# A change to a kernel

A Trainium2 kernel in Tile for eight cores. Each change is traced through the code before it is run; then its result is given, and at the end why.

## The inputs

From the reference program:

~~~python
D_MODEL = 1024
BATCH = 1
SEQ = 4096
DEPTH = 1
D_MIX = D_MODEL
D_POOL = D_MIX // 4
POOL_WINDOWS = (2, 4, 8, 16)
N_POOL_GROUPS = len(POOL_WINDOWS)
POOL_GROUP = D_POOL // N_POOL_GROUPS
D_RWKV = D_MIX - D_POOL
HEAD_SIZE = 64
N_RWKV_HEADS = D_RWKV // HEAD_SIZE
D_DECAY_LORA = 64
D_AAA_LORA = 64
D_GATE_LORA = 128
D_RWKV_IN = 3 * D_RWKV + D_DECAY_LORA + D_AAA_LORA + D_GATE_LORA
D_IN = D_POOL + D_RWKV_IN
N_GROUPS = 4
EXPERTS_PER_GROUP = 8
N_EXPERTS = N_GROUPS * EXPERTS_PER_GROUP
TOP_K = 2
D_EXPERT = D_MODEL // 4
ROW_BLOCK = 128
LN_EPS = 1e-5
LNX_EPS = 64e-5
DEEPNORM_ALPHA = (2.0 * DEPTH) ** 0.25
DEEPNORM_BETA = (8.0 * DEPTH) ** -0.25
kernel_name = "hybrid_pool_rwkv7_hiermoe_deepnorm"
~~~

## The kernel

This version passes the check below. Parts that the changes do not touch are left out, as marked.

~~~python
import math
from concourse import mybir
import concourse.bass as bass
from concourse.bass import IndirectOffsetOnAxis
from concourse.kernels.custom_comms.mesh import tile_mesh_allgather_device, tile_mesh_alltoall_device
from concourse.replica_groups import get_cc_xor_peer_info
F32 = mybir.dt.float32
BF = mybir.dt.bfloat16
I32 = mybir.dt.int32
U32 = mybir.dt.uint32
ALU = mybir.AluOpType
ACT = mybir.ActivationFunctionType
RG = [list(range(8))]
NOSYNC = mybir.DependencyInfo(mybir.DependencyClass.NoSync, mybir.DependencyReason.DATA)
T = 512
NT = 4
HALO = 16
TH = T + HALO
NP = 6
C = 64
NCH = T // C
ALPHA = 2.0 ** 0.25
GD = math.exp(-0.5)
CAP = 208
NB = 13
GS = 2
NBF = 36
LN_EPS = 1e-5
LNX_EPS = 64e-5
BIG = 100000.0
def input_shard_spec():
    return {}
def kernel(tc, ins, outs):
    nc = tc.nc
    V, S, G, PE, SY = nc.vector, nc.scalar, nc.gpsimd, nc.tensor, nc.sync
    x, out = ins["x"], outs[0]
    pid = nc.partition_id()
    snd = nc.dram_tensor("snd", [8 * CAP, 1024], BF)
    rcv = nc.dram_tensor("rcv", [8 * CAP, 1024], BF)
    ret = nc.dram_tensor("ret", [8 * CAP, 1024], BF)
    back = nc.dram_tensor("back", [8 * CAP, 1024], BF)
    def mm(o, l, r, start=True, stop=True):
        PE.matmul(o, lhsT=l, rhs=r, start=start, stop=stop)
    def act(o, i, f, bias=None, scale=None):
        kw = {}
        if bias is not None:
            kw["bias"] = bias
        if scale is not None:
            kw["scale"] = scale
        S.activation(o, i, f, **kw)
    def tt(o, a, b, op, eng=None):
        (eng or V).tensor_tensor(o, a, b, op=op)
    ctx_pools = []
    def pool(name, bufs=1, **kw):
        p = tc.tile_pool(name=name, bufs=bufs, **kw)
        ctx_pools.append(p)
        return p.__enter__()
    cst = pool("cst")
    big = pool("bigp", bufs=1)
    ps = pool("ps", bufs=2, space=bass.MemoryType.PSUM)
    wtp = pool("wtp")
    n_keep = len(ctx_pools)
    BANKS = {"one": 4, "pe": 2, "sc": 2}
    turn = ["one", "sc", "one", "pe", "one", "sc", "one", "pe"]
    def bank(tag):
        return ps.tile([128, 512], F32, tag=tag, bufs=BANKS[tag], name="p1")
    def p1():
        turn.append(turn.pop(0))
        return bank(turn[-1])
    pi = cst.tile([128, 1], I32, name="pi")
    G.iota(pi[:], pattern=[[0, 1]], base=0, channel_multiplier=1)
    pf = cst.tile([128, 1], F32, name="pf")
    V.tensor_copy(pf[:], pi[:])
    ident = cst.tile([128, 128], BF, name="ident")
    G.memset(ident[:], 0.0)
    G.affine_select(ident[:], ident[:], pattern=[[-1, 128]], compare_op=ALU.not_equal, fill=1.0, base=0, channel_multiplier=1)
    idp = cst.tile([128, 64], BF, name="idp")
    V.tensor_copy(idp[0:64, :], ident[0:64, 0:64])
    V.tensor_copy(idp[64:128, :], ident[64:128, 64:128])
    cmat = cst.tile([128, 64], BF, name="cmat")
    V.tensor_scalar(cmat[:], idp[:], -1.0 / 64.0, None, op0=ALU.add)
    bones = cst.tile([128, 128], BF, name="bones")
# ... lines 83 to 85 left out
    bones64 = cst.tile([128, 128], BF, name="bones64")
    V.tensor_scalar(bones64[:], bones[:], 1.0 / 64.0, None, op0=ALU.mult)
    ones = cst.tile([128, 128], BF, name="ones")
    V.memset(ones[:], 1.0)
    ti = cst.tile([128, 64], I32, name="ti")
    G.iota(ti[0:64, :], pattern=[[0, 64]], base=0, channel_multiplier=1)
    G.iota(ti[64:128, :], pattern=[[0, 64]], base=0, channel_multiplier=1)
    si = cst.tile([128, 64], I32, name="si")
    G.iota(si[:], pattern=[[1, 64]], base=0, channel_multiplier=0)
    xo_i = cst.tile([128, 64], I32, name="xo_i")
    tt(xo_i[:], ti[:], si[:], ALU.bitwise_xor)
    xo = cst.tile([128, 64], F32, name="xo")
    V.tensor_copy(xo[:], xo_i[:])
    tf = cst.tile([128, 64], F32, name="tf")
    V.tensor_copy(tf[:], ti[:])
    sf = cst.tile([128, 64], F32, name="sf")
    V.tensor_copy(sf[:], si[:])
    m_up = cst.tile([128, 64], BF, name="m_up")
    tt(m_up[:], tf[:], sf[:], ALU.is_lt)
    m_upi = cst.tile([128, 64], BF, name="m_upi")
    tt(m_upi[:], tf[:], sf[:], ALU.is_le)
    m_lo = cst.tile([128, 64], F32, name="m_lo")
    tt(m_lo[:], tf[:], sf[:], ALU.is_gt)
    m_upn = cst.tile([128, 64], BF, name="m_upn")
    V.tensor_scalar(m_upn[:], m_up[:], -1.0, None, op0=ALU.mult)
    m_upin = cst.tile([128, 64], BF, name="m_upin")
    V.tensor_scalar(m_upin[:], m_upi[:], -1.0, None, op0=ALU.mult)
    idn = cst.tile([128, 64], BF, name="idn")
    V.tensor_scalar(idn[:], idp[:], -1.0, None, op0=ALU.mult)
    lvh = {}
    t1s = [cst.tile([128, 64], F32, name=f"lt{i}") for i in range(2)]
    for b in (1, 2, 4, 8, 16, 32):
        m = cst.tile([128, 256], BF, name=f"lv{b}")
        t1 = t1s[b in (1, 4, 16)]
# ... lines 120 to 126 left out
        th = cst.tile([128, 32], BF, name=f"th{b}")
# ... lines 128 to 130 left out
    m1Th = cst.tile([128, 256], BF, name="m1Th")
# ... lines 132 to 134 left out
    smask = cst.tile([128, T], F32, name="smask")
    V.memset(smask[:], 1.0)
    V.memset(smask[:].rearrange("p (c t) -> p c t", t=C)[:, :, 0:1], 0.0)
    tri = cst.tile([128, 128], BF, name="tri")
    G.memset(tri[:], 1.0)
    G.affine_select(tri[:], tri[:], pattern=[[1, 128]], compare_op=ALU.is_gt, fill=0.0, base=0, channel_multiplier=-1)
    flg8 = cst.tile([128, 8], F32, name="flg8")
    V.memset(flg8[:], 1.0)
    V.memset(flg8[:, 0:1], 0.0)
    flag = cst.tile([128, 1], F32, name="flag")
    V.tensor_copy(flag[:], flg8[:, bass.ds(pid, 1)])
    i8_i = cst.tile([128, 8], I32, name="i8_i")
    G.iota(i8_i[:], pattern=[[1, 8]], base=0, channel_multiplier=0)
    i8 = cst.tile([128, 8], F32, name="i8")
    V.tensor_copy(i8[:], i8_i[:])
    i8m = cst.tile([128, 8], F32, name="i8m")
    V.tensor_scalar(i8m[:], i8[:], -16.0, None, op0=ALU.add)
    on8 = cst.tile([128, 8], F32, name="on8")
    V.memset(on8[:], 1.0)
    vb_i = cst.tile([128, NBF], I32, name="vb_i")
    G.iota(vb_i[:], pattern=[[128, NBF]], base=0, channel_multiplier=1)
    vb = cst.tile([128, NBF], F32, name="vb")
    V.tensor_copy(vb[:], vb_i[:])
    alf = cst.tile([128, 128], F32, name="alf")
    V.tensor_scalar(alf[:], ident[:], ALPHA, None, op0=ALU.mult)
    alh = cst.tile([128, 128], BF, name="alh")
    V.tensor_copy(alh[:], alf[:])
    all_ = cst.tile([128, 128], BF, name="all_")
    tt(all_[:], alf[:], alh[:], ALU.subtract)
    def bc(m, n=NCH):
        return m[:].unsqueeze(1).to_broadcast([128, n, 64])
    up = pool("up", bufs=3)
    wpool = pool("wpool")
    fp = pool("fp", bufs=1)
    xtok_ = [up.tile([128, 2, 1024], BF, name="xtok", tag="Xs", bufs=2) for _ in range(2)]
    for i in range(2):
        SY.dma_start(out=xtok_[i][:], in_=x[0, bass.ds(pid * T + i * 256, 256), :].rearrange("(a p) n -> p a n", p=128))
    xh = up.tile([HALO, 1024], BF, name="xh", tag="W2", bufs=4)
    SY.dma_start(out=xh[:], in_=x[0, bass.ds((pid * T + (4096 - HALO)) % 4096, HALO), :])
    pblk = cst.tile([64, 128], BF, name="pblk")
# ... lines 175 to 180 left out
        S.dma_start(out=pblk[r0:r0 + n, :], in_=src.rearrange("(a b) -> a b", b=128))
# ... lines 182 to 184 left out
    NCHK = 2816 // 256
    wt = [None] * NCHK
    order = [10, 1, 4, 7, 2, 5, 8, 3, 6, 9, 0]
    lw = cst.tile([128, 768], BF, name="lw")
    gup = cst.tile([128, 768], BF, name="gup")
    for n_, j in enumerate(order):
        wt[j] = wtp.tile([128, 8, 256], BF, name="wt", tag="wt", bufs=4)
# ... lines 192 to 196 left out
    def wcol(ft):
        j, o = ft // 2, (ft % 2) * 128
        return lambda k: wt[j][:, k, o:o + 128]
    pwb = cst.tile([128, 2, 128], BF, name="pwb")
# ... lines 201 to 203 left out
        S.dma_start(out=pwb[h0:h0 + 64, g // 2, h0:h0 + 64], in_=ins["pool_w"][0, g])
# ... lines 205 to 207 left out
    prm = cst.tile([128, 64], F32, name="prm")
    V.tensor_copy(prm[:], ptb[:, 0:64])
    omu = cst.tile([128, 20], F32, name="omu")
    V.tensor_scalar(omu[:], prm[:, 0:20], -1.0, 1.0, op0=ALU.mult, op1=ALU.add)
    omka = cst.tile([128, 6], F32, name="omka")
    V.tensor_scalar(omka[:], prm[:, prow["k_a"]:prow["k_a"] + 6], -1.0, 1.0, op0=ALU.mult, op1=ALU.add)
    def par(nm, i):
        return prm[:, prow[nm] + i:prow[nm] + i + 1]
    bonesR = cst.tile([128, NP, 128], BF, name="bonesR")
    for i in range(NP):
        V.tensor_scalar(bonesR[:, i, :], bones[:], par("r_k", i), None, op0=ALU.mult)
    cbias = cst.tile([128, 4], F32, name="cbias")
# ... lines 220 to 223 left out
    xT = wpool.tile([128, 8, TH], BF, name="xT")
# ... lines 225 to 238 left out
    zp = pool("zp", bufs=3)
    def project(ft, pk=None):
        w = wcol(ft)
        pz = [(pk or p1)(), (pk or p1)()]
        for hf in range(2):
            for k in range(8):
                mm(pz[hf][:, 0:264], w(k), xT[:, k, hf * 264:(hf + 1) * 264], start=(k == 0), stop=(k == 7))
        return pz
    def shifted(ft, dst, pk=None):
        pz = project(ft, pk)
        r = ft - 2
        zs = zp.tile([128, TH + 2], BF, name="zs")
        V.memset(zs[:, 0:1], 0.0)
        for hf in range(2):
            o = hf * 264
            act(zs[:, 1 + o:265 + o], pz[hf][:, 0:264], ACT.Copy, scale=prm[:, r:r + 1])
            V.scalar_tensor_tensor(dst[:, o:o + 264], pz[hf][:, 0:264], omu[:, r:r + 1], zs[:, o:o + 264], op0=ALU.mult, op1=ALU.add)
    poolT = big.tile([128, 2, T], BF, name="poolT")
    lz = zp.tile([128, TH], BF, name="lz", tag="lz", bufs=1)
    shifted(20, lz[:])
    lact = wpool.tile([128, T], BF, name="lact")
    sigs = [S.activation(lact[0:64, :], lz[0:64, HALO:], ACT.Tanh)]
    V.tensor_copy(lact[64:128, :], lz[64:128, HALO:])
    gz = zp.tile([128, TH], BF, name="gz", tag="lz", bufs=1)
    shifted(21, gz[:])
    gact = wpool.tile([128, T], BF, name="gact")
    sigs.append(S.activation(gact[:], gz[:, HALO:], ACT.Sigmoid))
    sigw, siga = [], []
    for p_ in range(NP):
# ... lines 268 to 270 left out
        sw = wpool.tile([128, T], BF, name=f"sw{p_}")
# ... lines 272 to 275 left out
        a_ = wpool.tile([128, T], BF, name=f"sa{p_}")
# ... lines 277 to 280 left out
    for i in sigs:
        tc.add_manual_dep(pre.ins, i.ins.name, NOSYNC, reason="the sigmoids use the table set before")
    def exp(o, i, f, **kw):
        i_ = S.activation(o, i, f, **kw)
        tc.add_manual_dep(i_.ins, pre.ins.name, NOSYNC, reason="uses the table set that holds both Exp and Ln")
    RqP = [big.tile([128, T], BF, name=f"RqP{i}") for i in range(NP)]
    Y0 = [big.tile([128, T], BF, name=f"Y0{i}") for i in range(NP)]
    G1 = [big.tile([128, T], BF, name=f"G1{i}") for i in range(NP)]
    G2 = [big.tile([128, T], BF, name=f"G2{i}") for i in range(NP)]
    pay = big.tile([128, NP, 128], BF, name="pay")
    def c3(ap):
        return ap.rearrange("p (c t) -> p c t", t=C)
    HS = (slice(0, 64), slice(64, 128))
    def units(o, l, r, start=True, stop=True):
        for c in range(NCH):
            for hs in HS:
                mm(o(hs, c), l(hs, c), r(hs, c), start=start, stop=stop)
    def us(t, w=64):
        return lambda hs, c: t[hs, c * w:(c + 1) * w]
    def us3(t, lo=0):
        return lambda hs, c: t[hs, c, lo:lo + 64]
    def halfq(q, b, bit):
        return q[:].rearrange("p (m w s) -> p m w s", w=2, s=b)[:, :, bit, :]
    def halfv(t, b, bit):
        return t[:].rearrange("p c (n w s) -> p (c n) w s", w=2, s=b)[:, :, bit, :]
    def cmp3(ap, b):
        return ap[:, 0:256].rearrange("p (m s) -> p m s", s=b)
    def c3x(q):
        return q[:].rearrange("p (c t) -> p c t", t=128)
    class St:
        pass
    def ew(p_, pew):
        s = St()
        def ftile(nm, dt=BF, n=T, bufs=1):
            return fp.tile([128, n], dt, name=nm, tag=nm, bufs=bufs)
# ... lines 316 to 326 left out
        cum = ftile("cum", F32)
        V.tensor_tensor_scan(cum[:], smask[:], sw[:], 0.0, op0=ALU.mult, op1=ALU.add)
        wb = fp.tile([128, NCH, C + 1], BF, name="wb", tag="wb")
# ... lines 330 to 335 left out
        kk = ftile("kk")
# ... lines 337 to 342 left out
        lnf = ftile("lnf", F32)
# ... lines 344 to 380 left out
    def utile(nm, w=64, bufs=2):
        return up.tile([128, NCH, w], BF, name=nm, tag=nm, bufs=bufs)
    def chain(s, p_, g):
        pp = p_ % GS
        def gram(l, r, mask, nm, pool_mask=False, bufs=2):
            q = bank("one")
            units(us(q), us(l), us(r))
            o = utile(nm, bufs=bufs)
            if pool_mask:
                act(o[:], c3(q[:]), ACT.Copy)
                tt(o[:], o[:], bc(mask), ALU.mult, G)
            else:
                tt(o[:], c3(q[:]), bc(mask), ALU.mult)
            return o
        NT_ = gram(s.Bn, s.Kt, m_upn, "NT_")
        q = bank("one")
        units(us(q), us(s.Kt), us(s.Bn))
        N1 = up.tile([128, 256], BF, name="N1", tag="N1", bufs=2)
# ... lines 399 to 404 left out
        P1 = up.tile([128, 256], BF, name="P1", tag="P1", bufs=2)
# ... lines 406 to 409 left out
        RH = utile("RH", 128)
        Vc, Bt, ktk = utile("Vc", bufs=4), utile("Bt", bufs=4), utile("ktk", bufs=4)
        def tokmajor(src, rhs, dst3):
            q = bank("one")
            units(us(q), us(src), lambda hs, c: rhs[hs, :])
            act(dst3, c3(q[:]), ACT.Copy)
        akT = rbT = rkT = None
        for li, b in enumerate((2, 4, 8, 16, 32)):
            X = Xz[b][pp]
# ... lines 419 to 444 left out
            elif li == 3:
                q = bank("one")
                units(us(q), us3(akT), us3(Vc))
                act(RH[:, :, 64:128], c3(q[:]), ACT.Copy)
            yield
        W2 = utile("W2", 128, 4)
        for hf in range(2):
            q = bank("one")
            qv = c3x(q)
            for c in range(4):
                for hs in HS:
                    mm(qv[hs, c, :], Pm[hs, hf * 4 + c, :], RH[hs, hf * 4 + c, :])
            act(W2[:, hf * 4:hf * 4 + 4, :], qv, ACT.Copy)
        yield
        q = bank("one")
        for c in range(NCH):
            for hs in HS:
                o = q[hs, c * 64:(c + 1) * 64]
                mm(o, idp[hs, :], idp[hs, :], start=True, stop=False)
                mm(o, W2[hs, c, 0:64], Bt[hs, c, :], start=False, stop=True)
        GT = utile("GT", bufs=4)
        act(GT[:], c3(q[:]), ACT.Copy)
        yield
        q = bank("one")
        for c in range(NCH):
            for hs in HS:
                o = q[hs, c * 64:(c + 1) * 64]
                mm(o, idp[hs, :], s.Rt[hs, c * 64:(c + 1) * 64], start=True, stop=False)
                mm(o, W2[hs, c, 0:64], rbT[hs, c, :], start=False, stop=True)
        Rq = up.tile([128, T], BF, name="Rq", tag="Rq", bufs=4)
        act(Rq[:], q[:], ACT.Copy)
        s.W2, s.GT, s.Bt, s.ktk, s.Vc, s.Rq, s.rbT, s.rkT = W2, GT, Bt, ktk, Vc, Rq, rbT, rkT
        yield
    def state_chain(ss, g):
        Xs = up.tile([128, NCH + 1, GS, 128], BF, name="Xs", tag="Xs", bufs=2)
        G.tensor_copy(Xs[:, 0, :, 0:64], bc(idp, GS))
        G.memset(Xs[:, 0, :, 64:128], 0.0)
        for c in range(NCH):
            q = bank("sc")
            qv = q[:, 0:GS * 128].rearrange("p (a n) -> p a n", n=128)
            for pp in range(GS):
                s = ss[pp]
                for hs in HS:
                    mm(qv[hs, pp, 64:128], s.Bt[hs, c, :], s.W2[hs, c, 64:128], start=True, stop=False)
                    mm(qv[hs, pp, 64:128], s.ktk[hs, c, :], s.Vc[hs, c, :], start=False, stop=False)
                    mm(qv[hs, pp, 64:128], s.GT[hs, c, :], Xs[hs, c, pp, 64:128], start=False, stop=True)
                    mm(qv[hs, pp, 0:64], s.GT[hs, c, :], Xs[hs, c, pp, 0:64])
            tt(Xs[:, c + 1, :, :], qv, dCg[g][:, :, c:c + 1].to_broadcast([128, GS, 128]), ALU.mult)
            yield
        for pp in range(GS):
            s = ss[pp]
            p_ = g * GS + pp
            q = bank("sc")
            units(us(q), lambda hs, c: Xs[hs, c, pp, 0:64], us(s.Rq))
            act(RqP[p_][:], q[:], ACT.Copy)
            yield
            q = bank("sc")
            for c in range(NCH):
                for hs in HS:
                    o = q[hs, c * 64:(c + 1) * 64]
                    mm(o, s.W2[hs, c, 64:128], s.rbT[hs, c, :], start=True, stop=False)
                    mm(o, s.Vc[hs, c, :], s.rkT[hs, c, :], start=False, stop=False)
                    mm(o, Xs[hs, c, pp, 64:128], s.Rq[hs, c * 64:(c + 1) * 64], start=False, stop=True)
            act(Y0[p_][:], q[:], ACT.Copy)
            yield
        q = bank("sc")
        for pp in range(GS):
            for hs in HS:
                mm(q[hs, pp * 64:(pp + 1) * 64], Xs[hs, NCH, pp, 0:64], idp[hs, :])
        act(pay[:, g * GS:g * GS + GS, 0:64], q[:, 0:GS * 64].rearrange("p (a n) -> p a n", n=64), ACT.Copy)
        G.tensor_copy(pay[:, g * GS:g * GS + GS, 64:128], Xs[:, NCH, :, 64:128])
    NEB = 4
    NG = NP // GS
    dCg = [fp.tile([128, GS, NCH], F32, name=f"dCg{g}") for g in range(NG)]
    Xz = {}
    for b in (2, 4, 8, 16, 32):
        Xz[b] = [up.tile([128, NCH, 64], BF, name=f"X{b}_{i}", bufs=1) for i in range(GS)]
        for i in range(GS):
            G.tensor_copy(Xz[b][i][:], bc(idp))
    def lockstep(gens):
        out_ = [None] * len(gens)
        live = list(range(len(gens)))
        while live:
            for i in list(live):
                try:
                    v = next(gens[i])
                    out_[i] = v if v is not None else out_[i]
                except StopIteration:
                    live.remove(i)
        return out_
    zt = wpool.tile([128, 1024], BF, name="zt")
    G.memset(zt[:], 0.0)
    def ew_group(g, res):
        for i in range(GS):
            for v in ew(g * GS + i, p1 if g == 0 else (lambda: bank("pe"))):
                yield
            res.append(v)
    def chain_group(g, ss):
        gens = [chain(ss[i], g * GS + i, g) for i in range(GS)]
        while gens:
            for q_ in list(gens):
                if next(q_, 1) == 1:
                    gens.remove(q_)
            yield
    def trace(*streams):
        live = [[g_, n, 0.0] for g_, n in streams]
        while live:
            for st in list(live):
                st[2] += st[1]
                while st[2] >= 1:
                    st[2] -= 1
                    if next(st[0], 1) == 1:
                        live.remove(st)
                        break
    def zero_fill():
        V.tensor_scalar(zt[:, 0:1], RqP[1][:, 0:1], 0.0, None, op0=ALU.mult)
        for buf in (snd, ret):
            bv = buf[:].rearrange("(r p) n -> p r n", p=128)
            SY.dma_start(out=bv, in_=zt[:].unsqueeze(1).to_broadcast([128, 8 * CAP // 128, 1024]))
        yield
    s0, s1, s2 = [], [], []
    trace((ew_group(0, s0), 1))
    trace((chain_group(0, s0), 1), (ew_group(1, s1), 1.3))
    trace((state_chain(s0, 0), 1), (chain_group(1, s1), 1), (ew_group(2, s2), 1.3))
    trace((state_chain(s1, 1), 1), (chain_group(2, s2), 1), (zero_fill(), 1))
    trace((state_chain(s2, 2), 1))
    winv = cst.tile([128, 2, 16], F32, name="winv")
    wfull = cst.tile([128, 2], F32, name="wfull")
    for g in range(4):
        V.memset(wfull[(g % 2) * 64:(g % 2) * 64 + 64, g // 2:g // 2 + 1], 1.0 / (2 << g))
    cnt_i = cst.tile([128, 16], I32, name="cnt_i")
    G.iota(cnt_i[:], pattern=[[1, 16]], base=1, channel_multiplier=0)
    cntf = cst.tile([128, 16], F32, name="cntf")
    V.tensor_copy(cntf[:], cnt_i[:])
    cinv = cst.tile([128, 16], F32, name="cinv")
    V.reciprocal(cinv[:], cntf[:])
    dinv = cst.tile([128, 16], F32, name="dinv")
    omf = cst.tile([128, 1], F32, name="omf")
    V.tensor_scalar(omf[:], flag[:], -1.0, 1.0, op0=ALU.mult, op1=ALU.add)
    for j in range(2):
        V.tensor_scalar(dinv[:], cinv[:], wfull[:, j:j + 1], wfull[:, j:j + 1], op0=ALU.max, op1=ALU.subtract)
        V.tensor_scalar(winv[:, j, :], dinv[:], omf[:], wfull[:, j:j + 1], op0=ALU.mult, op1=ALU.add)
    for j in range(2):
        pz = project(j)
        z0 = fp.tile([128, TH], F32, name="pz0", tag="cum")
        for hf in range(2):
            act(z0[:, hf * 264:(hf + 1) * 264], pz[hf][:, 0:264], ACT.Copy)
        s2 = fp.tile([128, TH], F32, name="ps2", tag="ps2")
        tt(s2[:, 1:], z0[:, 1:], z0[:, :TH - 1], ALU.add, G)
        dm = fp.tile([128, T], F32, name="dm", tag="lnf")
        hA, hB = slice(0, 64), slice(64, 128)
        s4 = fp.tile([128, TH], F32, name="ps4", tag="ps4")
        if j == 0:
            tt(s4[hB, 3:], s2[hB, 3:], s2[hB, 1:TH - 2], ALU.add, G)
            G.tensor_copy(s4[hA, HALO:], s2[hA, HALO:])
            fin_sum = s4
        else:
            tt(s4[:, 3:], s2[:, 3:], s2[:, 1:TH - 2], ALU.add, G)
            s8 = zp.tile([128, TH], F32, name="ps8", bufs=1)
            tt(s8[:, 7:], s4[:, 7:], s4[:, 3:TH - 4], ALU.add, G)
            fin_sum = s2
            tt(s2[hB, 15:], s8[hB, 15:], s8[hB, 7:TH - 8], ALU.add, G)
            G.tensor_copy(s2[hA, HALO:], s8[hA, HALO:])
        V.tensor_scalar(dm[:], fin_sum[:, HALO:], wfull[:, j:j + 1], None, op0=ALU.mult)
        tt(dm[:, 0:16], fin_sum[:, HALO:2 * HALO], winv[:, j, :], ALU.mult)
        db = fp.tile([128, T], BF, name="db", tag="kk")
        tt(db[:], dm[:], z0[:, HALO:], ALU.subtract)
        q = p1()
        mm(q[:], pwb[:, j, :], db[:])
        act(poolT[:, j, :], q[:], ACT.Copy, scale=par("pool_scale", j))
    for pl in reversed(ctx_pools[n_keep:]):
        pl.__exit__(None, None, None)
    del ctx_pools[n_keep:]
    wp2 = pool("wp2", reuse_waits="tile")
    wE = pool("wE", reuse_waits="tile")
    wpo = pool("wpo", reuse_waits="tile")
    fq = pool("fq", bufs=1, reuse_waits="tile")
    rt = wp2.tile([128, 8, 36], BF, name="rt")
    rbias = wp2.tile([128, 36], BF, name="rbias")
    lng = wp2.tile([128, 4, 1024], BF, name="lng")
    h = wp2.tile([128, NT, 1024], BF, name="h")
    wg = wE.tile([128, 4, 8, 512], BF, name="wg")
    wd = wE.tile([128, 4, 2, 1024], BF, name="wd")
    wo_ = []
    for j in range(4):
        w_ = wtp.tile([128, 8, 256], BF, name="wt", tag="wt", bufs=4)
        wv = w_[:].rearrange("p k n -> p (k n)").rearrange("p (k n) -> p k n", n=1024)
        SY.dma_start(out=wv, in_=ins["w_out"][0].rearrange("(k p) n -> p k n", p=128)[:, 2 * j:2 * j + 2, :])
        wo_.append(wv)
    xt2 = wpo.tile([128, NT, 1024], BF, name="xt2")
    rwT = wpo.tile([128, 6, T], BF, name="rwT")
    mixT = [poolT[:, 0, :], poolT[:, 1, :]] + [rwT[:, i, :] for i in range(6)]
    gath = fq.tile([128, 8, NP * 128], BF, name="gath")
    tile_mesh_allgather_device(tc, gath[:], pay[:].rearrange("p a n -> p (a n)"), "R p f -> S p R f", replica_groups=RG)
    g4 = gath[:].rearrange("p r (a n) -> p r a n", n=128)
    G.tensor_copy(xt2[:, :, 0:1], gath[:, 0:4, 0:1])
    G.tensor_copy(lng[:, :, 0:1], gath[:, 0:4, 0:1])
    G.tensor_copy(wg[:, :, 0, 0:512:256], gath[:, 0:4, 0:2])
    G.tensor_copy(wd[:, :, 0, 0:1], gath[:, 0:4, 0:1])
    G.tensor_copy(rt[:, 0, 0:8:4], gath[:, 0, 0:2])
    SY.dma_start(out=xt2[:], in_=x[0, bass.ds(pid * T, T), :].rearrange("(a p) n -> p a n", p=128))
    S.dma_start(out=rt[:, :, 0:4], in_=ins["router_group"][0].rearrange("(k p) n -> p k n", p=128))
    S.dma_start(out=rt[:, :, 4:36], in_=ins["router_expert"][0].rearrange("(k p) n -> p k n", p=128))
    S.dma_start(out=rbias[:, 0:4], in_=ins["router_group_b"][0].partition_broadcast(128))
    S.dma_start(out=rbias[:, 4:36], in_=ins["router_expert_b"][0].partition_broadcast(128))
    for i, nm in enumerate(("ln1_g", "ln1_b", "ln2_g", "ln2_b")):
        S.dma_start(out=lng[:, i, :], in_=ins[nm][0].partition_broadcast(128))
    for xx in range(4):
        e = pid + 8 * xx
        SY.dma_start(out=wg[:, xx, :, 0:256], in_=ins["exp_gate"][0, bass.ds(e, 1)].rearrange("o (k p) n -> p (o k) n", p=128))
        SY.dma_start(out=wg[:, xx, :, 256:512], in_=ins["exp_up"][0, bass.ds(e, 1)].rearrange("o (k p) n -> p (o k) n", p=128))
        SY.dma_start(out=wd[:, xx, :, :], in_=ins["exp_down"][0, bass.ds(e, 1)].rearrange("o (k p) n -> p (o k) n", p=128))
    Sall = fq.tile([128, 8, NP * 64], BF, name="Sall")
    V.memset(Sall[:, 0, :], 0.0)
    V.tensor_copy(Sall[:, 1, :].rearrange("p (a n) -> p a n", n=64), g4[:, 0, :, 64:128])
    for q_ in range(1, 7):
        q = p1()
        for p_ in range(NP):
            for hs in HS:
                mm(q[hs, p_ * 64:(p_ + 1) * 64], g4[hs, q_, p_, 0:64], Sall[hs, q_, p_ * 64:(p_ + 1) * 64])
        tt(Sall[:, q_ + 1, :].rearrange("p (a n) -> p a n", n=64), q[:, 0:384].rearrange("p (a n) -> p a n", n=64),
           g4[:, q_, :, 64:128], ALU.add)
    Sin = fq.tile([128, NP * 64], BF, name="Sin")
    V.tensor_copy(Sin[:], Sall[:, bass.ds(pid, 1), :].rearrange("p o n -> p (o n)"))
    for p_ in range(NP):
        q = p1()
        for hs in HS:
            mm(q[hs, :], Sin[hs, p_ * 64:(p_ + 1) * 64], RqP[p_][hs, :])
        yc = fq.tile([128, T], BF, bufs=3, name="yc", tag="yc")
        tt(yc[:], q[:], Y0[p_][:], ALU.add)
        sq = fq.tile([128, T], BF, bufs=3, name="sq", tag="sq")
        act(sq[:], yc[:], ACT.Square)
        pv = p1()
        mm(pv[:], bones64[:], sq[:])
        rs = fq.tile([128, T], BF, bufs=3, name="rs", tag="rs")
        lv = fq.tile([128, T], F32, bufs=3, name="lv", tag="lv")
        exp(lv[:], pv[:], ACT.Ln, bias=cbias[:, 1:2])
        exp(rs[:], lv[:], ACT.Exp, scale=-0.5)
        t1 = fq.tile([128, T], BF, bufs=3, name="t1", tag="t1")
        tt(t1[:], yc[:], G1[p_][:], ALU.mult)
        tt(t1[:], t1[:], rs[:], ALU.mult)
        tt(mixT[2 + p_], t1[:], G2[p_][:], ALU.add)
    def layernorm(src, dst, gi):
        st = lp.tile([128, 2, 6], F32, name="st")
        for i in range(2):
            V.bn_stats(st[:, i, :], src[i][:])
        mv = lp.tile([128, 2], F32, name="mv")
        V.bn_aggr(mv[:], st[:])
        rs = lp.tile([128, 2], F32, name="rsd")
        exp(rs[:, 0:1], mv[:, 1:2], ACT.Ln, bias=cbias[:, 2:3])
        exp(rs[:, 0:1], rs[:, 0:1], ACT.Exp, scale=-0.5)
        V.scalar_tensor_tensor(rs[:, 1:2], mv[:, 0:1], -1.0, rs[:, 0:1], op0=ALU.mult, op1=ALU.mult)
        t0 = lp.tile([128, 1024], BF, name="lt0")
        for i in range(2):
            act(t0[:, i * 512:(i + 1) * 512], src[i][:], ACT.Identity, scale=rs[:, 0:1], bias=rs[:, 1:2])
        tt(t0[:], t0[:], lng[:, gi, :], ALU.mult)
        tt(dst, t0[:], lng[:, gi + 1, :], ALU.add)
    ctx_pools.pop().__exit__(None, None, None)
    lp = pool("lp", bufs=2, reuse_waits="tile")
    lg = wp2.tile([128, NT, 36], F32, name="lg")
    for a in range(NT):
        q = [p1(), p1()]
        for hf in range(2):
            for k in range(8):
                mm(q[hf][:], mixT[k][:, a * 128:(a + 1) * 128], wo_[k // 2][:, k % 2, hf * 512:(hf + 1) * 512], start=(k == 0), stop=False)
            xs = xt2[:, a, hf * 512:(hf + 1) * 512]
            mm(q[hf][:], alh[:], xs, start=False, stop=False)
            mm(q[hf][:], all_[:], xs, start=False, stop=True)
        layernorm(q, h[:, a, :], 0)
        hT = lp.tile([128, 8, 128], BF, name="hT")
        q = p1()
        qb = q[:].bitcast(BF)
        for k in range(8):
            PE.transpose(qb[:, k * 128:(k + 1) * 128], h[:, a, k * 128:(k + 1) * 128], ident[:])
        act(hT[:].rearrange("p k t -> p (k t)"), qb, ACT.Copy)
        ql = p1()
        for k in range(8):
            mm(ql[:, 0:36], hT[:, k, :], rt[:, k, :], start=(k == 0), stop=(k == 7))
        tt(lg[:, a, :], ql[:, 0:36], rbias[:], ALU.add)
    AX = mybir.AxisListType.X
    def rc(nm, shape, dt=F32):
        return wp2.tile([128] + shape, dt, name=nm)
    def first_onehot(vals, mx, n, nm):
        eq = rc(nm + "e", [NT, n])
        tt(eq[:], vals, mx.to_broadcast([128, NT, n]), ALU.is_equal)
        tt(eq[:], eq[:], i8m[:, 0:n].unsqueeze(1).to_broadcast([128, NT, n]), ALU.mult)
        mn = rc(nm + "m", [NT, 1])
        V.tensor_reduce(mn[:], eq[:], op=ALU.min, axis=AX)
        o = rc(nm + "o", [NT, n])
        tt(o[:], i8m[:, 0:n].unsqueeze(1).to_broadcast([128, NT, n]), mn[:].to_broadcast([128, NT, n]), ALU.is_equal)
        return o
    gl = lg[:, :, 0:4]
    gmx = rc("gmx", [NT, 1])
    V.tensor_reduce(gmx[:], gl, op=ALU.max, axis=AX)
    ge = rc("ge", [NT, 4])
    tt(ge[:], gl, gmx[:].to_broadcast([128, NT, 4]), ALU.subtract)
    exp(ge[:], ge[:], ACT.Exp)
    gmk = first_onehot(gl, gmx[:], 4, "g1")
    el4 = rc("el4", [NT, 4, 8])
    tt(el4[:], lg[:, :, 4:36].rearrange("p a (g e) -> p a g e", e=8), gmk[:].unsqueeze(3).to_broadcast([128, NT, 4, 8]), ALU.mult)
    es = rc("es", [NT, 8])
    tt(el4[:, :, 0:2, :], el4[:, :, 0:2, :], el4[:, :, 2:4, :], ALU.add)
# ... lines 747 to 752 left out
    V.tensor_reduce(em[:, :, 1:2], es2[:], op=ALU.max, axis=AX)
    o8.append(first_onehot(es2[:], em[:, :, 1:2], 8, "o2"))
    oh = rc("oh", [NT, 2, 32])
    for j in range(2):
        tt(oh[:, :, j, :].rearrange("p a (g e) -> p a g e", e=8), gmk[:].unsqueeze(3).to_broadcast([128, NT, 4, 8]),
           o8[j][:].unsqueeze(2).to_broadcast([128, NT, 4, 8]), ALU.mult)
    Ms = rc("Ms", [NT, 32], BF)
    tt(Ms[:], oh[:, :, 0, :], oh[:, :, 1, :], ALU.add)
    gs = rc("gs", [NT, 1])
    V.reduce_sum(gs[:], ge[:], axis=AX)
    ex = rc("ex", [NT, 1])
    tt(ex[:], em[:, :, 1:2], em[:, :, 0:1], ALU.subtract)
    exp(ex[:], ex[:], ACT.Exp)
    den = rc("den", [NT, 1])
    V.scalar_tensor_tensor(den[:], ex[:], 1.0, gs[:], op0=ALU.add, op1=ALU.mult)
    wgt = rc("wgt", [NT, 2])
    V.reciprocal(wgt[:, :, 0:1], den[:])
    tt(wgt[:, :, 1:2], wgt[:, :, 0:1], ex[:], ALU.mult)
    q = p1()
    qp = q[:].rearrange("p (a e) -> p a e", e=32)
    for a in range(NT):
# ... lines 774 to 778 left out
    def scatter(done, buf, rows, src, n):
        i = G.indirect_dma_start(out=buf[:], out_offset=IndirectOffsetOnAxis(ap=rows, axis=0),
                                 in_=src, in_offset=None, bounds_check=n - 1, oob_is_err=False)
        for d in done:
            tc.declare_no_dep(i.ins, d.ins, reason="the scatters write disjoint rows")
        done.append(i)
    cnt = rc("cnt", [32])
    V.tensor_copy(cnt[:], qp[:, 4, :])
    call = rc("call", [8, 32])
    tile_mesh_allgather_device(tc, call[:], cnt[:], "R p f -> S p R f", replica_groups=RG)
    xoff = rc("xoff", [4, 8])
    V.memset(xoff[:, 0, :], 0.0)
# ... lines 791 to 793 left out
    dst = rc("dst", [NT, 32])
    tt(dst[:], qp[:, 0:4, :], xoff[:].rearrange("p x c -> p (x c)").unsqueeze(1).to_broadcast([128, NT, 32]), ALU.add)
    pos = rc("pos", [NT, 2])
    dcr = rc("dcr", [NT, 2])
    jk = rc("jk", [NT, 2, 32])
    tt(jk[:], oh[:], dst[:].unsqueeze(2).to_broadcast([128, NT, 2, 32]), ALU.mult)
    V.reduce_sum(pos[:], jk[:], axis=AX)
    jk8 = rc("jk8", [NT, 2, 8])
    for j in range(2):
        tt(jk8[:, :, j, :], o8[j][:], i8[:].unsqueeze(1).to_broadcast([128, NT, 8]), ALU.mult)
    V.reduce_sum(dcr[:], jk8[:], axis=AX)
    idxf = rc("idxf", [NT, 2])
# ... lines 806 to 812 left out
    for a in range(NT):
        for j in range(2):
            scatter(sent, snd, idx[:, a, j:j + 1], h[:, a, :], 8 * CAP)
    tile_mesh_alltoall_device(tc, rcv[:].flatten(), snd[:].flatten(), "R (S c) -> S (R c)", replica_groups=RG)
    def receiver(cap, nb, pre):
        cs8 = rc(pre + "cs8", [8])
        V.tensor_scalar(cs8[:], i8[:], float(cap), None, op0=ALU.mult)
        fidx = rc(pre + "fidx", [4, 9])
        V.memset(fidx[:], BIG)
        tt(fidx[:, :, 0:8], rxo[:], cs8[:].unsqueeze(1).to_broadcast([128, 4, 8]), ALU.add)
        tt(fidx[:, :, 0:8], fidx[:, :, 0:8], vst[:, :, 0:8], ALU.subtract)
        ff = fidx[:].rearrange("p x s -> p (x s)")
# ... lines 825 to 828 left out
        big3 = lp.tile([128, nb, 36], F32, name=pre + "big3", bufs=1)
# ... lines 830 to 855 left out
    vst = rc("vst", [4, 9])
    tt(vst[:], cst_[:], pst[:, 0:4].unsqueeze(2).to_broadcast([128, 4, 9]), ALU.add)
    rixi = receiver(CAP, NB, "f")
    xb = rc("xb", [NBF])
# ... lines 860 to 882 left out
    V.tensor_copy(fli[:], fl[:, 0:1])
    ep = pool("ep", bufs=2, reuse_waits="tile")
    xgs = [ep.tile([128, 1024], BF, name=f"xg{i}", bufs=1) for i in range(4)]
    for t_ in xgs:
        G.memset(t_[:].bitcast(F32), 0.0)
    def block_up(xg, xv):
        q = p1()
        qb = q[:].bitcast(BF)
        for k in range(8):
            PE.transpose(qb[:, k * 128:(k + 1) * 128], xg[:, k * 128:(k + 1) * 128], ident[:])
        xgT = ep.tile([128, 8, 128], BF, name="xgT", bufs=3)
        V.tensor_copy(xgT[:].rearrange("p k t -> p (k t)"), qb)
        q = p1()
        for k in range(8):
            mm(q[:], xgT[:, k, :], wg[:, bass.ds(xv, 1), k, :].rearrange("p o n -> p (o n)"), start=(k == 0), stop=(k == 7))
        sl = ep.tile([128, 256], BF, name="sl")
        act(sl[:], q[:, 0:256], ACT.Silu)
        hd = ep.tile([128, 256], BF, name="hd")
        tt(hd[:], q[:, 256:512], sl[:], ALU.mult)
        return hd
    def block_down(hd, xv, yo):
        q = p1()
        qb = q[:].bitcast(BF)
        for k in range(2):
            PE.transpose(qb[:, k * 128:(k + 1) * 128], hd[:, k * 128:(k + 1) * 128], ident[:])
        hdT = ep.tile([128, 256], BF, name="hdT")
        V.tensor_copy(hdT[:], qb[:, 0:256])
        for hf in range(2):
            q = p1()
            for k in range(2):
                mm(q[:], hdT[:, k * 128:(k + 1) * 128],
                   wd[:, bass.ds(xv, 1), k, hf * 512:(hf + 1) * 512].rearrange("p o n -> p (o n)"), start=(k == 0), stop=(k == 1))
            if hf == 0:
                act(yo[:, 0:512], q[:], ACT.Copy)
            else:
                V.tensor_copy(yo[:, 512:1024], q[:])
    def expert_blocks(nb, src, dest, rows, n, done):
        late = None
        for b in range(nb + 1):
# ... lines 922 to 928 left out
            if late is not None:
                hd, xv_, b_ = late
                yo = ep.tile([128, 1024], BF, name="yo", bufs=4)
# ... lines 932 to 934 left out
    expert_blocks(NB, rcv, ret, rixi, 8 * CAP, [])
    tile_mesh_alltoall_device(tc, back[:].flatten(), ret[:].flatten(), "R (S c) -> S (R c)", replica_groups=RG)
    yj = wp2.tile([128, NT, 2, 1024], BF, name="yj")
    G.memset(yj[:].rearrange("p a j n -> p (a j n)").bitcast(F32), 0.0)
# ... lines 939 to 943 left out
    with tc.If(flv > 0):
        full = [nc.dram_tensor(nm, [8 * T, 1024], BF) for nm in ("snd_f", "rcv_f", "ret_f", "back_f")]
# ... lines 946 to 953 left out
        for a in range(NT):
            for j in range(2):
                G.indirect_dma_start(out=sndf[:], out_offset=IndirectOffsetOnAxis(ap=idx2[:, a, j:j + 1], axis=0),
                                     in_=h[:, a, :], in_offset=None, bounds_check=8 * T - 1, oob_is_err=False)
        tile_mesh_alltoall_device(tc, rcvf[:].flatten(), sndf[:].flatten(), "R (S c) -> S (R c)", replica_groups=RG)
        rix2 = receiver(T, NBF, "s")
        expert_blocks(NBF, rcvf, retf, rix2, 8 * T, [])
        tile_mesh_alltoall_device(tc, backf[:].flatten(), retf[:].flatten(), "R (S c) -> S (R c)", replica_groups=RG)
        for a in range(NT):
            for j in range(2):
                G.indirect_dma_start(out=yj[:, a, j, :], out_offset=None, in_=backf[:],
                                     in_offset=IndirectOffsetOnAxis(ap=idx2[:, a, j:j + 1], axis=0), bounds_check=8 * T - 1, oob_is_err=False)
    for _ in range(4):
        ctx_pools.pop().__exit__(None, None, None)
    lp = pool("lp2", bufs=2, reuse_waits="tile")
    finp = pool("finp", reuse_waits="tile")
    fin = finp.tile([128, 7, NT, 1024], BF, name="fin")
    for r in range(7):
        (G if r % 2 else V).memset(fin[:, r].rearrange("p a n -> p (a n)").bitcast(F32), 0.0)
    with tc.collective(replica_groups=RG, shared_outs=[fin[:]], sems=NT) as cc:
        for a in range(NT):
            q = [p1(), p1()]
            for j in range(2):
                dg = lp.tile([128, 128], BF, name=f"dg{j}")
                V.tensor_scalar(dg[:], ident[:], wgt[:, a, j:j + 1], None, op0=ALU.mult)
                for hf in range(2):
                    mm(q[hf][:], dg[:], yj[:, a, j, hf * 512:(hf + 1) * 512], start=(j == 0), stop=False)
            for hf in range(2):
                mm(q[hf][:], alh[:], h[:, a, hf * 512:(hf + 1) * 512], start=False, stop=False)
                mm(q[hf][:], all_[:], h[:, a, hf * 512:(hf + 1) * 512], start=False, stop=True)
            layernorm(q, h[:, a, :], 2)
            for arm in tc.SwitchCoreId([mybir.EngineType.Pool], n=128):
                rank = arm.logical % 8
                if rank == 0:
# ... lines 988 to 992 left out
                    cc.wait_inc(cc.sems[a], inc, acquire=[fin[:, :, a, :]])
                else:
                    pi_ = get_cc_xor_peer_info(arm.logical, rank)
                    cc.remote_dma(fin[:, rank - 1, a, :], h[:, a, :], remote_sem=cc.sems[a], pid=pi_.peer_pid,
                                  routing_id=pi_.peer_routing_id, dma_engine_mask=pi_.peer_dma_mask)
            SY.dma_start(out=out[0, a * 128:(a + 1) * 128, :], in_=h[:, a, :])
            ov = out[0, 512:4096, :].rearrange("(r a p) n -> p r a n", p=128, a=NT)
            SY.dma_start(out=ov[:, :, a, :], in_=fin[:, :, a, :])
    for pl in reversed(ctx_pools):
        pl.__exit__(None, None, None)
~~~

## The check

Each version is built for the chip and then run in the instruction-level simulator with its race detector on. The run must end, and the outputs must be finite and agree with the reference within bounds. A version can fail by a data race, a semaphore race, a deadlock, NaN or inf, wrong values, a read of memory that it has not written, or a refusal by the build. The simulator fills memory that was never written with NaN and refuses most reads of bytes that still belong to an earlier tile. Tile gives a tile its slot at its first write; tiles of one tag take their slots in the order in which the code first writes them, while other ready work may be reordered; a deadlock over slots is found when the kernel is built.

## Change 1, to the kernel above

~~~diff
--- before.py
+++ after.py
@@ -562,12 +562,6 @@
             bv = buf[:].rearrange("(r p) n -> p r n", p=128)
             SY.dma_start(out=bv, in_=zt[:].unsqueeze(1).to_broadcast([128, 8 * CAP // 128, 1024]))
         yield
-    s0, s1, s2 = [], [], []
-    trace((ew_group(0, s0), 1))
-    trace((chain_group(0, s0), 1), (ew_group(1, s1), 1.3))
-    trace((state_chain(s0, 0), 1), (chain_group(1, s1), 1), (ew_group(2, s2), 1.3))
-    trace((state_chain(s1, 1), 1), (chain_group(2, s2), 1), (zero_fill(), 1))
-    trace((state_chain(s2, 2), 1))
     winv = cst.tile([128, 2, 16], F32, name="winv")
     wfull = cst.tile([128, 2], F32, name="wfull")
     for g in range(4):
@@ -584,45 +578,101 @@
     for j in range(2):
         V.tensor_scalar(dinv[:], cinv[:], wfull[:, j:j + 1], wfull[:, j:j + 1], op0=ALU.max, op1=ALU.subtract)
         V.tensor_scalar(winv[:, j, :], dinv[:], omf[:], wfull[:, j:j + 1], op0=ALU.mult, op1=ALU.add)
-    for j in range(2):
-        pz = project(j)
-        z0 = fp.tile([128, TH], F32, name="pz0", tag="cum")
-        for hf in range(2):
-            act(z0[:, hf * 264:(hf + 1) * 264], pz[hf][:, 0:264], ACT.Copy)
-        s2 = fp.tile([128, TH], F32, name="ps2", tag="ps2")
-        tt(s2[:, 1:], z0[:, 1:], z0[:, :TH - 1], ALU.add, G)
-        dm = fp.tile([128, T], F32, name="dm", tag="lnf")
-        hA, hB = slice(0, 64), slice(64, 128)
-        s4 = fp.tile([128, TH], F32, name="ps4", tag="ps4")
-        if j == 0:
-            tt(s4[hB, 3:], s2[hB, 3:], s2[hB, 1:TH - 2], ALU.add, G)
-            G.tensor_copy(s4[hA, HALO:], s2[hA, HALO:])
-            fin_sum = s4
-        else:
-            tt(s4[:, 3:], s2[:, 3:], s2[:, 1:TH - 2], ALU.add, G)
-            s8 = zp.tile([128, TH], F32, name="ps8", bufs=1)
-            tt(s8[:, 7:], s4[:, 7:], s4[:, 3:TH - 4], ALU.add, G)
-            fin_sum = s2
-            tt(s2[hB, 15:], s8[hB, 15:], s8[hB, 7:TH - 8], ALU.add, G)
-            G.tensor_copy(s2[hA, HALO:], s8[hA, HALO:])
-        V.tensor_scalar(dm[:], fin_sum[:, HALO:], wfull[:, j:j + 1], None, op0=ALU.mult)
-        tt(dm[:, 0:16], fin_sum[:, HALO:2 * HALO], winv[:, j, :], ALU.mult)
-        db = fp.tile([128, T], BF, name="db", tag="kk")
-        tt(db[:], dm[:], z0[:, HALO:], ALU.subtract)
-        q = p1()
-        mm(q[:], pwb[:, j, :], db[:])
-        act(poolT[:, j, :], q[:], ACT.Copy, scale=par("pool_scale", j))
+    def pooling():
+        for j in range(2):
+            pz = project(j, lambda: bank("pe"))
+            yield
+            z0 = fp.tile([128, TH], F32, name="pz0", tag="cum")
+            for hf in range(2):
+                act(z0[:, hf * 264:(hf + 1) * 264], pz[hf][:, 0:264], ACT.Copy)
+            s2 = fp.tile([128, TH], F32, name="ps2", tag="ps2")
+            tt(s2[:, 1:], z0[:, 1:], z0[:, :TH - 1], ALU.add, G)
+            yield
+            dm = fp.tile([128, T], F32, name="dm", tag="lnf")
+            hA, hB = slice(0, 64), slice(64, 128)
+            s4 = fp.tile([128, TH], F32, name="ps4", tag="ps4")
+            if j == 0:
+                tt(s4[hB, 3:], s2[hB, 3:], s2[hB, 1:TH - 2], ALU.add, G)
+                G.tensor_copy(s4[hA, HALO:], s2[hA, HALO:])
+                fin_sum = s4
+            else:
+                tt(s4[:, 3:], s2[:, 3:], s2[:, 1:TH - 2], ALU.add, G)
+                s8 = zp.tile([128, TH], F32, name="ps8", bufs=1)
+                tt(s8[:, 7:], s4[:, 7:], s4[:, 3:TH - 4], ALU.add, G)
+                fin_sum = s2
+                tt(s2[hB, 15:], s8[hB, 15:], s8[hB, 7:TH - 8], ALU.add, G)
+                G.tensor_copy(s2[hA, HALO:], s8[hA, HALO:])
+            V.tensor_scalar(dm[:], fin_sum[:, HALO:], wfull[:, j:j + 1], None, op0=ALU.mult)
+            tt(dm[:, 0:16], fin_sum[:, HALO:2 * HALO], winv[:, j, :], ALU.mult)
+            db = fp.tile([128, T], BF, name="db", tag="kk")
+            tt(db[:], dm[:], z0[:, HALO:], ALU.subtract)
+            q = bank("pe")
+            mm(q[:], pwb[:, j, :], db[:])
+            act(poolT[:, j, :], q[:], ACT.Copy, scale=par("pool_scale", j))
+            yield
+    s0, s1, s2 = [], [], []
+    trace((ew_group(0, s0), 1))
+    trace((chain_group(0, s0), 1), (ew_group(1, s1), 1.3))
+    trace((state_chain(s0, 0), 1), (chain_group(1, s1), 1), (ew_group(2, s2), 1.3))
+    trace((state_chain(s1, 1), 1), (chain_group(2, s2), 1), (zero_fill(), 1), (pooling(), 0.5))
+    for _ in range(2):
+        ctx_pools.pop().__exit__(None, None, None)
+    gp = pool("gp", reuse_waits="tile")
+    def exchange(g):
+        gath = gp.tile([128, 8, GS * 128], BF, name=f"gath{g}")
+        tile_mesh_allgather_device(tc, gath[:], pay[:, g * GS:(g + 1) * GS, :].rearrange("p a n -> p (a n)"), "R p f -> S p R f", replica_groups=RG)
+        gaths.append(gath)
+        yield
+        g4 = gath[:].rearrange("p r (a n) -> p r a n", n=128)
+        Sall = gp.tile([128, 8, GS * 64], BF, name=f"Sall{g}")
+        V.memset(Sall[:, 0, :], 0.0)
+        V.tensor_copy(Sall[:, 1, :].rearrange("p (a n) -> p a n", n=64), g4[:, 0, :, 64:128])
+        for q_ in range(1, 7):
+            q = bank("pe")
+            for pp in range(GS):
+                for hs in HS:
+                    mm(q[hs, pp * 64:(pp + 1) * 64], g4[hs, q_, pp, 0:64], Sall[hs, q_, pp * 64:(pp + 1) * 64])
+            tt(Sall[:, q_ + 1, :].rearrange("p (a n) -> p a n", n=64), q[:, 0:GS * 64].rearrange("p (a n) -> p a n", n=64),
+               g4[:, q_, :, 64:128], ALU.add)
+            yield
+        Sin = gp.tile([128, GS * 64], BF, name=f"Sin{g}")
+        V.tensor_copy(Sin[:], Sall[:, bass.ds(pid, 1), :].rearrange("p o n -> p (o n)"))
+        for pp in range(GS):
+            p_ = g * GS + pp
+            q = bank("one")
+            for hs in HS:
+                mm(q[hs, :], Sin[hs, pp * 64:(pp + 1) * 64], RqP[p_][hs, :])
+            yc = gp.tile([128, T], BF, bufs=3, name="yc", tag="yc")
+            tt(yc[:], q[:], Y0[p_][:], ALU.add)
+            sq = gp.tile([128, T], BF, bufs=2, name="sq", tag="sq")
+            act(sq[:], yc[:], ACT.Square)
+            pv = bank("one")
+            mm(pv[:], bones64[:], sq[:])
+            lv = gp.tile([128, T], F32, bufs=2, name="lv", tag="lv")
+            exp(lv[:], pv[:], ACT.Ln, bias=cbias[:, 1:2])
+            rs = gp.tile([128, T], BF, bufs=2, name="rs", tag="rs")
+            exp(rs[:], lv[:], ACT.Exp, scale=-0.5)
+            t1 = gp.tile([128, T], BF, bufs=2, name="t1", tag="t1")
+            tt(t1[:], yc[:], G1[p_][:], ALU.mult)
+            tt(t1[:], t1[:], rs[:], ALU.mult)
+            tt(RqP[p_][:], t1[:], G2[p_][:], ALU.add)
+            yield
+    gaths = []
+    def exchanges(*gs_):
+        for g in gs_:
+            yield from exchange(g)
+    trace((state_chain(s2, 2), 1), (exchanges(0, 1), 1.5))
+    trace((exchanges(2), 1))
     for pl in reversed(ctx_pools[n_keep:]):
         pl.__exit__(None, None, None)
     del ctx_pools[n_keep:]
     wp2 = pool("wp2", reuse_waits="tile")
-    wE = pool("wE", reuse_waits="tile")
-    wpo = pool("wpo", reuse_waits="tile")
-    fq = pool("fq", bufs=1, reuse_waits="tile")
+    xt2 = wp2.tile([128, NT, 1024], BF, name="xt2")
     rt = wp2.tile([128, 8, 36], BF, name="rt")
     rbias = wp2.tile([128, 36], BF, name="rbias")
     lng = wp2.tile([128, 4, 1024], BF, name="lng")
     h = wp2.tile([128, NT, 1024], BF, name="h")
+    wE = pool("wE", reuse_waits="tile")
     wg = wE.tile([128, 4, 8, 512], BF, name="wg")
     wd = wE.tile([128, 4, 2, 1024], BF, name="wd")
     wo_ = []
@@ -631,12 +681,8 @@
         wv = w_[:].rearrange("p k n -> p (k n)").rearrange("p (k n) -> p k n", n=1024)
         SY.dma_start(out=wv, in_=ins["w_out"][0].rearrange("(k p) n -> p k n", p=128)[:, 2 * j:2 * j + 2, :])
         wo_.append(wv)
-    xt2 = wpo.tile([128, NT, 1024], BF, name="xt2")
-    rwT = wpo.tile([128, 6, T], BF, name="rwT")
-    mixT = [poolT[:, 0, :], poolT[:, 1, :]] + [rwT[:, i, :] for i in range(6)]
-    gath = fq.tile([128, 8, NP * 128], BF, name="gath")
-    tile_mesh_allgather_device(tc, gath[:], pay[:].rearrange("p a n -> p (a n)"), "R p f -> S p R f", replica_groups=RG)
-    g4 = gath[:].rearrange("p r (a n) -> p r a n", n=128)
+    mixT = [poolT[:, 0, :], poolT[:, 1, :]] + [RqP[i][:] for i in range(6)]
+    gath = gaths[-1]
     G.tensor_copy(xt2[:, :, 0:1], gath[:, 0:4, 0:1])
     G.tensor_copy(lng[:, :, 0:1], gath[:, 0:4, 0:1])
     G.tensor_copy(wg[:, :, 0, 0:512:256], gath[:, 0:4, 0:2])
@@ -654,36 +700,6 @@
         SY.dma_start(out=wg[:, xx, :, 0:256], in_=ins["exp_gate"][0, bass.ds(e, 1)].rearrange("o (k p) n -> p (o k) n", p=128))
         SY.dma_start(out=wg[:, xx, :, 256:512], in_=ins["exp_up"][0, bass.ds(e, 1)].rearrange("o (k p) n -> p (o k) n", p=128))
         SY.dma_start(out=wd[:, xx, :, :], in_=ins["exp_down"][0, bass.ds(e, 1)].rearrange("o (k p) n -> p (o k) n", p=128))
-    Sall = fq.tile([128, 8, NP * 64], BF, name="Sall")
-    V.memset(Sall[:, 0, :], 0.0)
-    V.tensor_copy(Sall[:, 1, :].rearrange("p (a n) -> p a n", n=64), g4[:, 0, :, 64:128])
-    for q_ in range(1, 7):
-        q = p1()
-        for p_ in range(NP):
-            for hs in HS:
-                mm(q[hs, p_ * 64:(p_ + 1) * 64], g4[hs, q_, p_, 0:64], Sall[hs, q_, p_ * 64:(p_ + 1) * 64])
-        tt(Sall[:, q_ + 1, :].rearrange("p (a n) -> p a n", n=64), q[:, 0:384].rearrange("p (a n) -> p a n", n=64),
-           g4[:, q_, :, 64:128], ALU.add)
-    Sin = fq.tile([128, NP * 64], BF, name="Sin")
-    V.tensor_copy(Sin[:], Sall[:, bass.ds(pid, 1), :].rearrange("p o n -> p (o n)"))
-    for p_ in range(NP):
-        q = p1()
-        for hs in HS:
-            mm(q[hs, :], Sin[hs, p_ * 64:(p_ + 1) * 64], RqP[p_][hs, :])
-        yc = fq.tile([128, T], BF, bufs=3, name="yc", tag="yc")
-        tt(yc[:], q[:], Y0[p_][:], ALU.add)
-        sq = fq.tile([128, T], BF, bufs=3, name="sq", tag="sq")
-        act(sq[:], yc[:], ACT.Square)
-        pv = p1()
-        mm(pv[:], bones64[:], sq[:])
-        rs = fq.tile([128, T], BF, bufs=3, name="rs", tag="rs")
-        lv = fq.tile([128, T], F32, bufs=3, name="lv", tag="lv")
-        exp(lv[:], pv[:], ACT.Ln, bias=cbias[:, 1:2])
-        exp(rs[:], lv[:], ACT.Exp, scale=-0.5)
-        t1 = fq.tile([128, T], BF, bufs=3, name="t1", tag="t1")
-        tt(t1[:], yc[:], G1[p_][:], ALU.mult)
-        tt(t1[:], t1[:], rs[:], ALU.mult)
-        tt(mixT[2 + p_], t1[:], G2[p_][:], ALU.add)
     def layernorm(src, dst, gi):
         st = lp.tile([128, 2, 6], F32, name="st")
         for i in range(2):
@@ -699,7 +715,6 @@
             act(t0[:, i * 512:(i + 1) * 512], src[i][:], ACT.Identity, scale=rs[:, 0:1], bias=rs[:, 1:2])
         tt(t0[:], t0[:], lng[:, gi, :], ALU.mult)
         tt(dst, t0[:], lng[:, gi + 1, :], ALU.add)
-    ctx_pools.pop().__exit__(None, None, None)
     lp = pool("lp", bufs=2, reuse_waits="tile")
     lg = wp2.tile([128, NT, 36], F32, name="lg")
     for a in range(NT):
@@ -963,7 +978,7 @@
             for j in range(2):
                 G.indirect_dma_start(out=yj[:, a, j, :], out_offset=None, in_=backf[:],
                                      in_offset=IndirectOffsetOnAxis(ap=idx2[:, a, j:j + 1], axis=0), bounds_check=8 * T - 1, oob_is_err=False)
-    for _ in range(4):
+    for _ in range(3):
         ctx_pools.pop().__exit__(None, None, None)
     lp = pool("lp2", bufs=2, reuse_waits="tile")
     finp = pool("finp", reuse_waits="tile")
~~~

### Trace

1. The diff, hunk by hunk.
 - Hunk 1 removes the five `trace(...)` lines from their old place, before `winv`.
 - Hunk 2 makes the pooling loop a generator `pooling()` on `bank("pe")` and puts back four traces, the fourth with `(pooling(), 0.5)`. It then pops two pools, opens `gp`, and defines `exchange(g)`: gather of one third of `pay`, the `Sall` scan, `Sin`, and output per pair written into `RqP[p_]`. Two more traces follow, then the remaining pools close. `xt2` moves into `wp2`; `wpo` and `fq` go.
 - Hunk 3 builds `mixT` from `poolT` and `RqP`, and sets `gath = gaths[-1]`.
 - Hunk 4 removes the old scan and output loop.
 - Hunk 5 removes the pop of `fq`.
 - Hunk 6 changes the late pops from 4 to 3.

2. Pool stack. `n_keep` is 4: `cst`, `big`, `ps`, `wtp`. Then come `up`, `wpool`, `fp`, `zp`. Two pops therefore close `zp`, then `fp`. `gp` is opened on top of `wpool`, where `fp` began. `reversed(ctx_pools[n_keep:])` closes `gp`, `wpool`, `up`: last in, first out. Later the stack is `wp2`, `wE`, `lp`, `ep`; `range(3)` closes `ep`, `lp`, `wE` and keeps `wp2` with `h`, `yj` and `wgt`. The counts agree.

3. `pooling()` in trace 4. Do its three `pe` banks per `j` suit two slots? `project(j, lambda: bank("pe"))` takes two; both are read by `act` into `z0`; then `q = bank("pe")` takes a freed one, read by `act` into `poolT`. No third bank is needed before the first two are free. All `ew` users of `pe` were traced in trace 3 or earlier. This closes.

4. Pooling's SBUF tags. `cum`, `lnf` and `kk` have one slot each, and `chain_group(2, s2)` runs beside them. Could the chain still read an `ew` tile in one of these tags? The printed chain reads `s.Bn`, `s.Kt`, `s.Rt`; which tags these carry is in lines left out. In either case the new tile only waits for the old tile's readers, and nothing in the chain reads `dm`, `db` or `z0`, so no cycle shows. `wfull` and `winv` are written before `pooling()` reads them. The inner `s2` is local to the generator, so the list `s2` is untouched.

5. What does `state_chain(s2, 2)` read after the two pops? It is now traced in `trace((state_chain(s2, 2), 1), (exchanges(0, 1), 1.5))`, after `fp` and `zp` close.
 - `s.Bt`, `s.W2`, `s.ktk`, `s.Vc`, `s.GT`, `s.Rq` come from `utile` or `up.tile`: `up` is still open. `rbT` and `rkT` are made in lines left out.
 - `Xs` is `up.tile`, and `idp` is in `cst`.
 - `dCg[g][:, :, c:c + 1]` is read in all eight trips `c = 0..7`. `dCg = [fp.tile([128, GS, NCH], F32, name=f"dCg{g}") for g in range(NG)]` belongs to `fp`, which is closed.

 So eight VectorE multiplies read `dCg[2]` after its pool is gone.

6. Do the bytes get a new owner? The `dCg` tiles are requested before any `ew` call requests an `fp` tile, each 2*8*4 = 64 bytes per partition. `gp` takes over the region of `fp`. Its first tile is `gath0`, 8*256*2 = 4096 bytes, followed by `Sall0`, 2048 bytes. If tags are laid out in the order of their requests, `dCg[2]` lies inside the first few hundred bytes, under `gath0`. That layout is likely, not printed.

7. Is the late read ordered with the write of `gath0`? In trace 5 the first round advances `state_chain` once (`c = 0`) and `exchanges` once (the gather of group 0). Trips `c = 1..7` are written in the code after the gather that writes `gath0`. `gath0` needs only `pay[:, 0:2, :]`, written by `state_chain(s0, 0)` in trace 3. No data dependency holds the gather behind group 2. Only slot release can hold it: if the release of `dCg[2]` is fixed at the close of `fp`, it covers the accesses so far and misses these eight; if it counts every access in the whole program, `gath0` waits for them. The printed code does not say which.

8. The same pattern a second time. `gath = gaths[-1]` is `gath2` in `gp`, and `gp` closes before `wp2` opens. The five copies such as `G.tensor_copy(xt2[:, :, 0:1], gath[:, 0:4, 0:1])` read it afterwards. Before the change `gath` was in `fq`, still open at those copies. Could their own destinations lie over `gath2`? `wp2` and `wE` start at the base of `up`; `wE` alone is 32768 + 16384 bytes, and the sizes of `up` and `wpool` are partly left out. The overlap cannot be settled. With overlap, a copy would wait for a release that waits for the copy.

9. The scan in `exchange`. For `q_ = 1`, four matmuls fill columns 0..127 of one `pe` bank, each a complete group with start and stop, so no open partial sum is cleared. The PSUM page of the Trainium skill has `first_mm` clear bits, not data, so earlier columns survive. `q_ = 6` writes `Sall[:, 7, :]`. `Sall[:, 0, :]` is memset and `Sall[:, 1, :]` is copied, so `Sall[:, bass.ds(pid, 1), :]` is written for every `pid` from 0 to 7. One PSUM input per VectorE add is legal.

10. The output loop. `RqP[p_]` is read by the two matmuls into `q`, then overwritten by the last `tt`, which depends on `q` through `yc`: the tracked order holds. `yc` has three slots and the others two; each is consumed within its trip. `zero_fill` reads `RqP[1]` earlier, as a tracked access. `mixT` takes `RqP[i][:]`, 512 columns in BF, the shape of `rwT`.

11. `pay` slices. The gather of group `g` reads `pay[:, 2g:2g+2, :]`, 256 contiguous elements; group 2 is gathered in trace 6, after `state_chain(s2, 2)` writes `pay[:, 4:6, :]`. `yield from` and `gaths` resolve before first use. The growth in space is small beside the removed `fq` and `wpo`; `gp` is about 32 KiB in place of `fp` and `zp`, whose total cannot be formed.

12. Weighing. Arithmetic, banks, pool counts and shapes hold. Two tiles are read after their pools closed: `dCg[2]` eight times while `gath0` is being filled in the same region, and `gath2` five times. The first is met earlier. The forecast is a failure in which the read of `dCg[2]` finds bytes handed to another tile; a build refusal or a race report for the same read is the near alternative. A pass would need the releases to count accesses made after the close, and the riskiest access would then be that `dCg[2]` read.

Verdict before the run: it reads memory that it has not written, or goes out of bounds (chance of passing: 30 in 100).

### Result

The version deadlocked.

~~~text
concourse.bass_interp.DeadlockException: Deadlock detected!
Tile p1_5923 (needed by I-5934, InstMatmult from kernel.py::43) is waiting for a slot of tag 'sc' of pool 'ps' (bufs=2); all of that tag's slots are held by p1_5809, p1_5866.
If the tiles on a line above must be live at the same time, raise bufs= for their tag or give some of them another tag.
Core 0, ins I-5754, BassTilePoolBoundary (release boundary of pool gp) from kernel.py::667 deadlocked waiting for instruction I-5781, InstTensorCopy from kernel.py::689 to complete in instruction I-5754
Core 0, ins I-5754, BassTilePoolBoundary (release boundary of pool gp) from kernel.py::667 deadlocked waiting for instruction I-5780, InstTensorCopy from kernel.py::688 to complete in instruction I-5754
Core 0, ins I-5754, BassTilePoolBoundary (release boundary of pool gp) from kernel.py::667 deadlocked waiting for instruction I-10432, BassTileRelease from test.py::544 to start in instruction I-5754
Core 0, ins I-5765, BassTilePoolBoundary (alloc boundary of pool wE) from kernel.py::57 deadlocked waiting for instruction I-5754, BassTilePoolBoundary (release boundary of pool gp) from kernel.py::667 to start in instruction I-5765
Core 0, ins I-5780, InstTensorCopy from kernel.py::688 deadlocked waiting for instruction I-5765, BassTilePoolBoundary (alloc boundary of pool wE) from kernel.py::57 to complete in instruction I-5780
Core 0, ins I-5781, InstTensorCopy from kernel.py::689 deadlocked waiting for instruction I-5765, BassTilePoolBoundary (alloc boundary of pool wE) from kernel.py::57 to complete in instruction I-5781
Core 0, ins I-5792, InstDMACopy from kernel.py::700 deadlocked waiting for instruction I-5765, BassTilePoolBoundary (alloc boundary of pool wE) from kernel.py::57 to complete in instruction I-5792
Core 0, ins I-5792, InstDMACopy from kernel.py::700 deadlocked waiting for instruction I-5780, InstTensorCopy from kernel.py::688 to complete in instruction I-5792
[cut]
~~~

## Trying a fix

Step 8 found it: I-5780 and I-5781 read `gath2` but wait for I-5765, the alloc boundary of `wE`; that waits for I-5754, the release boundary of `gp`, which waits for both copies. Step 5's `dCg[2]` is the same slip, mended too. The message is cut.

~~~diff
--- before.py
+++ after.py
@@ -516,5 +516,5 @@
     NEB = 4
     NG = NP // GS
-    dCg = [fp.tile([128, GS, NCH], F32, name=f"dCg{g}") for g in range(NG)]
+    dCg = [big.tile([128, GS, NCH], F32, name=f"dCg{g}") for g in range(NG)]
     Xz = {}
     for b in (2, 4, 8, 16, 32):
@@ -664,4 +664,6 @@
     trace((state_chain(s2, 2), 1), (exchanges(0, 1), 1.5))
     trace((exchanges(2), 1))
+    hold = big.tile([128, 8, 2], BF, name="hold")
+    G.tensor_copy(hold[:], gaths[-1][:, :, 0:2])
     for pl in reversed(ctx_pools[n_keep:]):
         pl.__exit__(None, None, None)
@@ -683,5 +685,5 @@
         wo_.append(wv)
     mixT = [poolT[:, 0, :], poolT[:, 1, :]] + [RqP[i][:] for i in range(6)]
-    gath = gaths[-1]
+    gath = hold
     G.tensor_copy(xt2[:, :, 0:1], gath[:, 0:4, 0:1])
     G.tensor_copy(lng[:, :, 0:1], gath[:, 0:4, 0:1])
~~~

`hold` is written while `gp` is open and lies in `big`, so the five copies still follow the third gather but no longer hold the release of `gp`. All their slices fit in `[128, 8, 2]`. `dCg` in `big` costs 192 bytes per partition and `hold` 32, probably affordable. Gathers may now overlap the last state chain, and the deadlock may have hidden a race or a space fault. A pass is more likely than not. Chance of passing: 77 in 100.

The patched version passed the check.

The run confirms that the circular wait is gone and that the check passes; the patched version was not run on a chip. The patch cures the fault for the check and keeps the change. "Step 5's `dCg[2]` is the same slip" holds only for the late read: `state_chain(s2, 2)` needs nothing from `gp`, so no circle shows. No run tested that hunk alone. The price is 224 lasting bytes per partition; `hold` could also lie in `cst`.

## Why change 1 failed

The rule comes from the message: a pool's release boundary also waits for accesses written after its close, and a later pool's alloc boundary can wait for that release. Before the change `gath` lay in `fq`, opened after `wp2`, `wE` and `wpo` and popped only after the output loop. No pool that a copy writes to could then wait for `fq`. The 'sc' line is likely a consequence of the halted ordering.

On a chip. The build stops while the instructions are being ordered, so no program exists and nothing reaches a chip.

The trace in hindsight. Step 8 reached the place and even wrote "a copy would wait for a release that waits for the copy". It left this unsettled because the byte overlap could not be formed, and step 12 ranked it second. The order in which the pools open and close, set against the old order, was the warning that needed no byte count.

Step 7 left open whether a late read of `dCg[2]` finds foreign bytes, but step 12 made that the forecast, and this was false. The message shows releases counting later accesses, the second branch that step 7 left open. In the failing version `gp` therefore most likely waits for the `dCg` reads, and `state_chain(s2, 2)` needs nothing from `gp`, so that wait can end. Step 12 also said that, if the releases counted accesses after the close, the riskiest access would be the `dCg[2]` read. That was false: such counting is what closes the circle through `gath2`.

To carry over. When a change moves a tile into a pool that closes earlier, or closes its pool earlier, list every access to the tile written after the close. Ask whether that access uses, or waits for something that uses, a tile of a pool opened after the close that takes the same space; if it does, release and allocation wait on each other.
